# A change to a kernel

A Trainium2 kernel in Tile. Each change is traced through the code before it is run; then its result is given, and at the end why.

## The inputs

From the reference program:

~~~python
D_MODEL = 1024
BATCH = 1
SEQ = 512
DEPTH = 1
D_MIX = D_MODEL
D_LRU = D_MIX // 2
LRU_BLOCKS = 8
LRU_BLOCK = D_LRU // LRU_BLOCKS
CONV_WIDTH = 4
LRU_C = 8.0
N_HEADS = 8
N_KV_HEADS = 2
GQA_GROUP = N_HEADS // N_KV_HEADS
HEAD_DIM = (D_MIX - D_LRU) // N_HEADS
D_ATTN = N_HEADS * HEAD_DIM
WINDOW = 128
BLOCK_Q = 128
D_FF = 2816
RMS_EPS = 1e-6
D_IN = 2 * D_LRU + (N_HEADS + 2 * N_KV_HEADS) * HEAD_DIM
MASK_VALUE = -1e30
kernel_name = "hybrid_rglru_swa_sink_macaron"
_drawn_inputs = setup_inputs
def setup_inputs(seed: int = 0) -> dict:
    key = jax.random.key(seed)
    ks = jax.random.split(key, 32)
    f32 = jnp.float32
    def nrm(k, shape, scale):
        return jax.random.normal(k, shape, f32) * scale
    def gain(k, n):
        return 1.0 + 0.05 * jax.random.normal(k, (DEPTH, n), f32)
    u = jax.random.uniform(ks[13], (DEPTH, D_LRU), f32, 0.9, 0.999)
    return {
        "x": jax.random.normal(ks[0], (BATCH, SEQ, D_MODEL), f32),
        "ffn1_pre_g": gain(ks[1], D_MODEL),
        "ffn1_w_gu": nrm(ks[2], (DEPTH, D_MODEL, 2 * D_FF), D_MODEL ** -0.5),
        "ffn1_w_down": nrm(ks[3], (DEPTH, D_FF, D_MODEL), D_FF ** -0.5),
        "ffn1_post_g": gain(ks[4], D_MODEL),
        "mix_pre_g": gain(ks[5], D_MODEL),
        "w_in": nrm(ks[6], (DEPTH, D_MODEL, D_IN), D_MODEL ** -0.5),
        "conv_w": nrm(ks[7], (DEPTH, CONV_WIDTH, D_LRU), CONV_WIDTH ** -0.5),
        "conv_b": nrm(ks[8], (DEPTH, D_LRU), 0.01),
        "w_rg": nrm(ks[9], (DEPTH, LRU_BLOCKS, LRU_BLOCK, LRU_BLOCK), LRU_BLOCK ** -0.5),
        "b_rg": nrm(ks[10], (DEPTH, D_LRU), 0.01),
        "w_ig": nrm(ks[11], (DEPTH, LRU_BLOCKS, LRU_BLOCK, LRU_BLOCK), LRU_BLOCK ** -0.5),
        "b_ig": nrm(ks[12], (DEPTH, D_LRU), 0.01),
        "lru_lambda": jnp.log(u) - jnp.log1p(-u),
        "sinks": nrm(ks[14], (DEPTH, N_HEADS), 1.0),
        "g_lru_out": gain(ks[15], D_LRU),
        "g_attn_out": gain(ks[16], D_ATTN),
        "w_o": nrm(ks[17], (DEPTH, D_MIX, D_MODEL), D_MIX ** -0.5),
        "mix_post_g": gain(ks[18], D_MODEL),
        "ffn2_pre_g": gain(ks[19], D_MODEL),
        "ffn2_w_gu": nrm(ks[20], (DEPTH, D_MODEL, 2 * D_FF), D_MODEL ** -0.5),
        "ffn2_w_down": nrm(ks[21], (DEPTH, D_FF, D_MODEL), D_FF ** -0.5),
        "ffn2_post_g": gain(ks[22], D_MODEL),
    }
def setup_inputs(seed=0):
    import zlib
    import numpy as np
    out = dict(_drawn_inputs(seed))
    spreads = {}
    factors = {'conv_b': 2.778, 'b_rg': 39.638, 'b_ig': 28.127, 'ffn2_post_g': 3.582}
    for name, (base, spread) in spreads.items():
        noise = np.random.default_rng([zlib.crc32(name.encode()), seed]).standard_normal(out[name].shape)
        drawn = base * np.exp(spread * noise) if base else spread * noise
        out[name] = __import__('jax').numpy.asarray(drawn.astype(out[name].dtype))
    for name, factor in factors.items():
        out[name] = (out[name] * factor).astype(out[name].dtype)
    return out
~~~

## The kernel

This version passes the check below. Parts that the changes do not touch are left out, as marked.

~~~python
from contextlib import ExitStack
import concourse.bass as bass
import concourse.tile as tile
from concourse import mybir
from concourse.masks import make_identity
from concourse._compat import with_exitstack
F32 = mybir.dt.float32
F32R = mybir.dt.float32r
U8 = mybir.dt.uint8
AF = mybir.ActivationFunctionType
ALU = mybir.AluOpType
AX = mybir.AxisListType
P = 128
T = 512
NB = T // P
D = 1024
KD = D // P
F = 2816
FC = F // P
C = 512
KC = C // P
HD = 64
# ... lines 23 to 29 stand in the diff
CLASSIC1, CLASSIC2 = 4, 6
SEVEN_DOWN1, SEVEN_DOWN2 = (4, 16), (6, 18)
PUMPS = [(2, 1)] * 8 + [(1, 1), (1, 0), (4, 0)]
FILLS = {1: 4, 2: 5, 4: 5, 5: 5, 7: 5}
WARM = 6
AHEAD = 4
LATE = 3
ROWS = [
    ("ffn1_post_g", KD), ("mix_pre_g", KD), ("mix_post_g", KD), ("ffn2_pre_g", KD),
    ("conv_w", 4 * KC), ("conv_b", KC), ("b_rg", KC), ("b_ig", KC), ("lru_lambda", KC),
    ("g_lru_out", KC), ("g_attn_out", KC),
]
class Weights:
    def __init__(self):
        self.raws, self.tiles, self.left, self.units = [], {}, [], []
        self.loaded = self.rounded = self.split = self.taken = 0
        self.ready, self.todo, self.owed = {}, [], []
    def raw(self, load):
        self.raws.append(load)
        self.left.append(0)
        return len(self.raws) - 1
    def unit(self, raw, cast, low, pre=None):
        self.units.append((raw, cast, low, pre))
        self.left[raw] += 1
    def load(self, n=1):
        for _ in range(n):
            self.load_one()
    def load_one(self):
        if self.loaded < len(self.raws):
            self.tiles[self.loaded] = self.raws[self.loaded]()
            self.loaded += 1
    def round(self):
        if self.rounded < len(self.units):
            raw, cast, _, pre = self.units[self.rounded]
            if pre:
                pre()
            self.ready[self.rounded] = cast(self.tiles[raw])
            self.rounded += 1
    def fill(self, n, early=False):
        while self.split < min(self.taken + n, len(self.units)):
            if self.rounded == self.split:
                self.round()
            raw, _, low, _ = self.units[self.split]
            low(self.tiles[raw], *self.ready[self.split])
            self.split += 1
            self.left[raw] -= 1
            if not self.left[raw]:
                if self.owed:
                    self.owed.pop(0)()
# ... lines 79 to 82 left out
    def later(self, n, fn, *args):
        self.todo.append((self.taken + n, fn, args))
    def take(self, ahead=AHEAD):
        self.fill(1 + ahead, ahead >= AHEAD)
        self.taken += 1
        todo, self.todo = self.todo, []
        for i, fn, args in todo:
            if i <= self.taken:
                fn(*args)
            else:
                self.todo.append((i, fn, args))
        return self.ready.pop(self.taken - 1)
@with_exitstack
def tile_layer(ctx: ExitStack, tc: tile.TileContext, out: bass.AP, **ins: bass.AP):
    nc = tc.nc
    pe, dve, act, pool, sync = nc.tensor, nc.vector, nc.scalar, nc.gpsimd, nc.sync
    const = ctx.enter_context(tc.tile_pool(name="const", bufs=1))
    big = ctx.enter_context(tc.tile_pool(name="big", bufs=1))
    wpool = ctx.enter_context(tc.tile_pool(name="wpool", bufs=1))
    tmp = ctx.enter_context(tc.tile_pool(name="tmp", bufs=2))
    small = ctx.enter_context(tc.tile_pool(name="small", bufs=4))
    psum = ctx.enter_context(tc.tile_pool(name="psum", bufs=8, space=bass.MemoryType.PSUM))
    hbm = ctx.enter_context(tc.tile_pool(name="hbm", bufs=1, space=bass.MemoryType.DRAM))
    E = mybir.EngineType
    ctx.enter_context(tc.manual_schedule(engines={E.PE, E.DVE, E.Activation, E.Pool, E.SP}))
    ALL = slice(0, T)
    HALF = [slice(0, T // 2), slice(T // 2, T)]
    HALF_D = [slice(0, T), slice(T, D)]
    def bank(name):
# ... lines 112 to 117 stand in the diff
    w1, w2, w_in, w_o = ins["ffn1_w_gu"], ins["ffn2_w_gu"], ins["w_in"], ins["w_o"]
    def load_raw(srcs, nk, w, name):
        raw = wpool.tile([P, nk * w], F32, tag="raw", name=f"raw_{name}", bufs=NRAW).rearrange("p (k c) -> p k c", k=nk)
        o = 0
        for src in srcs:
            n = src.shape[1]
            sync.dma_start(raw[:, :, o:o + n], src.rearrange("(k p) c -> p k c", p=P))
# ... lines 125 to 137 left out
    def w_tiles(nk, c, name):
        return (wpool.tile([P, nk, c], F32R, tag="whi", name=f"whi_{name}", bufs=NWS),
                wpool.tile([P, nk, c], F32R, tag="wlo", name=f"wlo_{name}", bufs=NWS))
    def add_unit(r, part, nk, c, name, low=dve):
        def two(t, like):
            return t.rearrange("p k (i d) -> p k i d", i=2) if len(like.shape) == 4 else t
        def cast(raw):
            x, (hi, lo) = part(raw), w_tiles(nk, c, name)
            for ks in shared.parts if low is shared else [slice(0, nk)]:
                act.copy(two(hi, x)[:, ks], x[:, ks])
            return hi, lo
        def take_low(raw, hi, lo):
            x = part(raw)
# ... lines 151 to 155 left out
    def add_cols(src, c, nk, name, r0=0, low=(dve, dve)):
        return add_pair([src[0, r0 * P:(r0 + nk) * P, c * P:(c + 2) * P]], nk, f"{name}{c}_", low)
# ... lines 158 to 163 left out
    def add_quad(w_gu, f, name):
        half = slice(0, D // 2), slice(D // 2, D)
        srcs = [[w_gu[0, ks, o + f * P:o + (f + 2) * P] for o in (0, F)] for ks in half]
        rx, ry = (W.raw(lambda i=i: load_raw(srcs[i], 4, 4 * P, f"{name}{'xy'[i]}{f}_")) for i in range(2))
        gate, up = slice(0, 2 * P), slice(2 * P, 4 * P)
        a, c, b, d = (rx, gate), (rx, up), (ry, gate), (ry, up)
        def of(block):
            return W.tiles[block[0]][:, :, block[1]]
        def unit(block, n, pre=None):
            def cast(raw):
                assert ry < W.loaded
                hi, lo = w_tiles(4, 2 * P, f"{name}{n}{f}_")
# ... lines 176 to 189 left out
    def add_octo(w_gu, f, name):
        def srcs(half, q):
            r = half * (D // 2) + q * 2 * P
            return [w_gu[0, r:r + 2 * P, o + f * P:o + (f + 4) * P] for o in (0, F)]
        rx, ry = ([W.raw(lambda half=half, q=q: load_raw(srcs(half, q), 2, 8 * P, f"{name}{'xy'[half]}{f}{q}_")) for q in range(2)] for half in range(2))
        gate, up = slice(0, T), slice(T, 2 * T)
        def of(block):
            return W.tiles[block[0]][:, :, block[1]]
        def unit(block, n, pre=None):
            def cast(raw):
                hi, lo = w_tiles(2, T, f"{name}{n}{f}_")
# ... lines 201 to 216 left out
    def add_seven_down(wd, f, name):
        rx, ry = (W.raw(lambda i=i: load_raw([wd[0, (f + k) * P:(f + k + 2) * P, HALF_D[i]] for k in (0, 2)], 2, D, f"{name}{'yx'[i]}d{f}_")) for i in (1, 0))
        first, second = HALF_D
        b11, b21, b12, b22 = (ry, first), (ry, second), (rx, first), (rx, second)
# ... lines 221 to 245 left out
    for g, (f0, f1) in enumerate(GROUPS1):
# ... lines 247 to 284 left out
    for f0, f1 in GROUPS2:
# ... lines 286 to 341 left out
    half_g = const.tile([P, KD], F32, name="half_g")
    nsink = const.tile([P, 8], F32, name="nsink")
    def colrange(name):
        lo, n = col_of[name]
# ... lines 346 to 348 left out
    def make_cols():
# ... lines 350 to 352 left out
        dve.tensor_scalar(half_g, colrange("ffn1_post_g"), 0.5, None, op0=ALU.mult)
        dve.tensor_scalar(nsink, sinks, -1.0, None, op0=ALU.mult)
    def mm3(ps, w, k, x, start, stop):
        (hi, lo), (xh, xl) = w, x
        pe.matmul(ps, hi[:, k, :], xh, start=start, stop=False)
        pe.matmul(ps, hi[:, k, :], xl, start=False, stop=False)
        pe.matmul(ps, lo[:, k, :], xh, start=False, stop=stop)
# ... lines 360 to 367 left out
    def k_high(ws, banks, xs, sl, ks):
        for k in ks:
            xh = xs[k][0][:, sl]
            for (hi, lo), ps in zip(ws, banks):
                pe.matmul(ps[:, sl], hi[:, k, :], xh, start=k == 0, stop=False)
                pe.matmul(ps[:, sl], lo[:, k, :], xh, start=False, stop=False)
    def k_low(ws, banks, xs, sl):
        n = len(xs)
        for (hi, lo), ps in zip(ws, banks):
# ... lines 377 to 382 left out
    class InvRms:
        def __init__(self, accs, mean, half, name, eps=eps):
            self.accs, self.mean, self.half, self.name, self.eps = accs, mean, half, name, eps
        def stats(self):
            self.ps = ps = bank(f"rms_{self.name}")
            for i in range(2):
                b = 2 * self.half + i
# ... lines 390 to 404 left out
    def stream():
        xs = [wpool.tile([P, 4 * T], F32, tag="raw", name=f"xT{i}", bufs=NRAW) for i in range(2)]
        return xs, [x[:, c * T:(c + 1) * T] for x in xs for c in range(4)]
    x_tiles, xT = stream()
    xT_hbm = [hbm.tile([P, 4 * T], F32, name=f"xT_hbm{i}") for i in range(2)]
    def x_parts(name):
        return [(t2k(f"xh_{name}{c}", F32R), t2k(f"xl_{name}{c}", F32R)) for c in range(KD)]
# ... lines 412 to 415 left out
    class Next:
        def __init__(self, name, pre=None, gain=None, dealt=False):
# ... lines 418 to 421 left out
            self.acc = tmp.tile([P, T], F32, tag="acc", name=f"acc_n{name}", bufs=3)
            self.rms = [InvRms([self.acc], mean_d, h, f"n{name}{h}") for h in range(2)]
            self.R = None
# ... lines 425 to 428 left out
        def sum_squares(self, h):
            sl = HALF[h]
            for c in range(KD):
                if c == 0:
                    act.activation(self.acc[:, sl], xT[c][:, sl], AF.Square)
                else:
                    sq = square(xT[c][:, sl], sl, f"n{self.name}{c}{h}")
                    (dve if h else pool).tensor_add(self.acc[:, sl], self.acc[:, sl], sq)
        def stats(self):
            for h in range(2):
                self.rms[h].stats()
        def spread(self):
            if self.R is None:
                self.R = big.tile([P, T], F32, tag="R", name=f"R_{self.name}")
                for h in range(2):
                    act.copy(self.R[:, HALF[h]], self.rms[h].spread())
        def sums(self, k):
            n = f"{self.name}{k}"
            xa, xb, t13, t24 = (wt(f"{s}_{n}") for s in ("xa", "xb", "ta", "tb"))
            b11 = t2k(f"b11_{n}", F32R)
            highs = [t2k(f"{s}h_{n}", F32R) for s in ("b2", "t13", "t24")]
            l, r = HALF
            dealt = (lambda t: t.rearrange("p (t b) -> p b t", b=NB)) if self.dealt else lambda t: t
            for x, c in ((xa, k), (xb, k + 4)):
                dve.scalar_tensor_tensor(x.rearrange("p (b t) -> p b t", b=NB) if self.dealt else x, dealt(xT[c]), self.gain(c), dealt(self.R), op0=ALU.mult, op1=ALU.mult)
            act.copy(b11[:, l], xa[:, l])
            dve.tensor_sub(t13[:, l], xa[:, r], xa[:, l])
            dve.tensor_sub(t13[:, r], xb[:, r], xa[:, r])
            dve.tensor_sub(t24[:, l], xb[:, r], t13[:, l])
            dve.tensor_sub(t24[:, r], xb[:, l], t24[:, l])
            for h, x in zip(highs, (xb, t13, t24)):
                act.copy(h, x)
            self.made = n, xa, b11, highs, (xb, t13, t24)
        def lows(self, k):
            n, xa, b11, highs, xs = self.made
            l, r = HALF
            dve.tensor_sub(b11[:, r], xa[:, l], b11.bitcast(F32)[:, l])
            self.t["b11", k] = b11[:, l], b11[:, r]
            for s, h, x, names in zip(("b2", "t13", "t24"), highs, xs, (("b21", "b22"), ("t1", "t3"), ("t2", "t4"))):
                lo = t2k(f"{s}l_{n}", F32R)
# ... lines 469 to 471 left out
    class Residual:
        def __init__(self, name, gain):
            self.name, self.gain, self.two = name, gain, False
            self.ys = [None] * KD
            self.acc, self.acc2 = (tmp.tile([P, T], F32, tag="acc", name=f"acc{i}_{name}", bufs=3) for i in "ab")
            self.rms = [InvRms([self.acc2], mean_d, h, f"{name}{h}") for h in range(2)]
        def chunk(self, c, ps, part=None, eng=pool, first=None):
            if part is not None:
                (dve.tensor_sub if c >= KD // 2 else dve.tensor_add)(part, ps, part)
            else:
                part = t2k(f"y_{self.name}{c}")
                dve.tensor_copy(part, ps)
            self.ys[c] = part
            self.two = self.two or eng is not pool
            acc = self.acc if eng is pool else self.acc2
            if (c == 0) if first is None else first:
                act.activation(acc, part, AF.Square)
            else:
                eng.tensor_add(acc, acc, square(part, ALL, f"{self.name}{c}"))
        def late(self, c, ps, part, h):
            sl = HALF[h]
            if part is not None:
                self.ys[c] = part
                (dve.tensor_sub if c >= KD // 2 else dve.tensor_add)(part[:, sl], ps[:, sl], part[:, sl])
            else:
                if self.ys[c] is None:
                    self.ys[c] = t2k(f"y_{self.name}{c}")
                dve.tensor_copy(self.ys[c][:, sl], ps[:, sl])
        def late_square(self, c, h):
            self.sq = square(self.ys[c][:, HALF[h]], HALF[h], f"{self.name}{c}{h}")
        def late_add(self, h, first):
            sl = HALF[h]
            if first and not self.two:
                dve.tensor_add(self.acc2[:, sl], self.acc[:, sl], self.sq)
                return
            if first:
                dve.tensor_add(self.acc2[:, sl], self.acc2[:, sl], self.acc[:, sl])
            dve.tensor_add(self.acc2[:, sl], self.acc2[:, sl], self.sq)
        def scale(self, c, h, bc):
            y = self.ys[c][:, HALF[h]]
            dve.scalar_tensor_tensor(y, y, self.gain(c), bc, op0=ALU.mult, op1=ALU.mult)
        def add(self, c, h):
            sl = HALF[h]
            (pool if c % 2 else dve).tensor_add(xT[c][:, sl], self.ys[c][:, sl], xT[c][:, sl])
    def boundary(res, late, xs, parts, nxt, name):
        for i, (c, w) in enumerate(late):
            b = product(w, xs, HALF[0], f"{name}y{c}0")
            res.late(c, b, parts and parts[c], 0)
            res.late_square(c, 0)
            res.late_add(0, i == 0)
            W.fill((2, 3, 3)[i])
        def steps(ks, h, bc):
            for k in ks:
                res.scale(k, h, bc)
            for k in ks:
                res.add(k, h)
# ... lines 528 to 530 left out
        def spread(h):
            bcs[h] = res.rms[h].spread()
# ... lines 533 to 536 left out
        hooks = [{}, {n // 2: res.rms[0].stats, n // 2 + 1: lambda: W.fill(4)}, {0: spread_a}]
        for i, (c, w) in enumerate(late):
            b = product(w, xs, HALF[1], f"{name}y{c}1", hooks[i])
            if i == LATE - 1:
                for k in (2, 3):
                    res.scale(k, 0, bcs[0])
                res.add(2, 0)
                res.add(3, 0)
                res.late_add(1, False)
            res.late(c, b, parts and parts[c], 1)
            if i == LATE - 1:
                nxt.high(2, 0)
            res.late_square(c, 1)
# ... lines 550 to 560 left out
        banks = [bank(f"{name}n{i}") for i in range(4)]
# ... lines 562 to 585 left out
    class Hidden:
# ... lines 587 to 612 left out
        def form(self, name, x):
            self.high(name, x)
            self.low(name)
        def seven_left(self, f, x, second):
            self.blocks[second, 0] = x
            self.form("a12" if second else "a11", x)
        def seven_right(self, f, x, second):
            self.blocks[second, 1] = x
            a11, a21 = self.blocks[0, 0], self.blocks[0, 1]
            if not second:
                s3 = wt(f"s3{self.name}{f}")
                dve.tensor_sub(s3, a11, a21)
                self.form("s3", s3)
                return
            a12, a22 = self.blocks[1, 0], x
            s1, s2, s4 = (wt(f"{s}{self.name}{f}") for s in ("s1", "s2", "s4"))
            dve.tensor_sub(s1, a22, a21)
            dve.scalar_tensor_tensor(s2, s1, -1.0, a11, op0=ALU.mult, op1=ALU.subtract)
            for name, y in (("a22", a22), ("s1", s1), ("s2", s2)):
                W.later(1, self.high, name, y)
            def last_sum():
                dve.scalar_tensor_tensor(s4, s2, -1.0, a12, op0=ALU.mult, op1=ALU.subtract)
                self.high("s4", s4)
                self.low("s1")
            self.steps = [lambda: self.low("s2"), last_sum, lambda: self.low("s4"), lambda: self.low("a22")]
        def quad(self, f, last, ahead, seven_down=False, beside=lambda i: None):
            n = f"{self.name}{f}"
            l, r = HALF
            hs = None if seven_down else [(t2k(f"hh{n}{j}", F32R), t2k(f"hl{n}{j}", F32R)) for j in range(2)]
            def seven(b, form, first, ahead=AHEAD):
                hi, lo = W.take(ahead)
                for j in range(2):
                    o, js = b[:, HALF[j]], slice(j * P, (j + 1) * P)
                    for k in range(4):
                        xh, xl = self.nxt.t[form, k]
                        for i, (w, x) in enumerate(((hi, xh), (hi, xl), (lo, xh))):
                            pe.matmul(o, w[:, k, js], x, start=first and i + j + k == 0, stop=k == 3 and i == 2, skip_group_check=True)
            def low_parts(x, h):
                if seven_down:
                    (self.seven_right if h else self.seven_left)(f, x, last)
                    return
                def own(t):
                    return t.rearrange("p (t b) -> p b t", b=NB)[:, 2 * h:2 * h + 2] if self.nxt.dealt else t[:, HALF[h]]
# ... lines 656 to 662 left out
            def last_half():
                dve.tensor_mul(g1, g1, u4)
            A, D, B = (bank(f"{s}{n}") for s in "adb")
            p1, p7, u4 = (wt(f"{s}{n}") for s in ("p1", "p7", "u4"))
            u2, g1 = ((t2k if seven_down else wt)(f"{s}{n}") for s in ("u2", "g1"))
            seven(A, "b11", True)
# ... lines 669 to 673 left out
            act.copy(u2, A)
# ... lines 675 to 683 left out
            dve.tensor_add(u2, u2, D)
            dve.tensor_mul(u2, p1, u2)
            W.later(1, low_parts, u2, 0)
            beside(5)
            seven(A, "b22", False, ahead)
            act.activation(g1, A, AF.Silu)
            if last:
                last_half()
                low_parts(g1, 1)
            else:
                W.later(1, last_half)
                W.later(2, low_parts, g1, 1)
            if not seven_down:
                for j in range(2):
                    self.hs[f + j] = hs[j]
        def octo(self, f, beside):
# ... lines 700 to 703 left out
            h_hbm = hbm.tile([4 * P, T], F32, name=f"h_{n}")
            def seven(b, form, first, i):
                for q in range(2):
                    hi, lo = W.take()
                    for tb in range(2):
                        blk = slice(tb * P, (tb + 1) * P)
                        for k in range(2):
                            xh, xl = self.nxt.t[form, 2 * q + k]
                            for j, (x, w) in enumerate(((xh, hi), (xl, hi), (xh, lo))):
# ... lines 713 to 717 left out
            def turned(xs, h):
                for tb, x in enumerate(xs):
                    dve.transpose(z.rearrange("p (j n b) -> p b j n", n=32, b=NB)[:, 2 * h + tb], x.rearrange("p (j n) -> p j n", n=32))
                def put():
                    for i in range(4):
                        sync.dma_start(h_hbm[:, i * P:(i + 1) * P].rearrange("(j a) n -> a j n", a=32), z[32 * i:32 * (i + 1)].rearrange("p (j n) -> p j n", n=P))
                if h:
# ... lines 725 to 734 stand in the diff
            seven(A, "b11", True, 0)
            each(act.copy, B, A)
            seven(Dd, "t3", True, 1)
            each(act.copy, p7, Dd)
            seven(A, "t2", False, 2)
            each(act.copy, u2, A)
# ... lines 741 to 746 left out
            each(add, u2, Dd)
            each(mul, u2, p1)
            W.later(1, turned, u2, 0)
            seven(A, "b22", False, 6)
            each(silu, g1, A)
            W.later(1, each, mul, g1, u4)
            W.later(1, turned, g1, 1)
            return h_hbm
# ... lines 755 to 763 stand in the diff
                self.seven_left(f, x[0, 0], 0)
            return {2: [fetch], 3.5: [begin], 4.5: [lambda: self.seven_right(f, x[0, 1], 0)], 5: [lambda: self.seven_left(f, x[1, 0], 1)],
                    5.5: [lambda: self.seven_right(f, x[1, 1], 1)], 6: [lambda: self.steps.pop(0)()]}
        def fetched(self, f, h_hbm):
            for c in range(f, f + 4):
                x = t2k(f"hx{self.name}{c}")
                sync.dma_start(x, h_hbm[(c - f) * P:(c - f + 1) * P])
                self.u[c] = x
        def classic(self, n, banks, extra, ahead=AHEAD):
            xs, nxt = self.nxt.xs, self.nxt
            extra = dict(extra)
# ... lines 775 to 777 left out
            for f in range(2, n):
                pg = product(W.take(ahead), xs, name=f"pg{self.name}{f}", hooks={4: nxt.stats} if f == 2 and nxt.R is None else {})
# ... lines 780 to 794 left out
                pu = product(W.take(ahead), xs, name=f"pu{self.name}{f}")
# ... lines 796 to 800 left out
            return [self.hs.pop(f) for f in range(n)]
        def chunks(self, f0, f1, ahead=AHEAD):
            for f in range(f0, f1, 2):
                self.quad(f, f == f1 - 2, ahead if f == f1 - 2 else AHEAD)
            return [self.hs.pop(f) for f in range(f0, f1)]
        def last_chunks(self, f, h_hbm, extra):
            self.fetched(f, h_hbm)
            todo = list(range(f, f + 4))
            self.quad(f + 4, True, AHEAD, beside=lambda i: (extra.get(i, lambda: None)(), self.split(todo.pop(0)) if i > 1 else None))
            return [self.hs.pop(c) for c in range(f, f + 6)]
        def seven_forms(self, f):
            self.forms, self.blocks = {}, {}
            for i in (0, 1):
                self.quad(f + 2 * i, i, AHEAD, True)
            return self.forms
    def seven_down(hid, f, one, part, forms=None):
        forms = forms or hid.seven_forms(f)
        A, B, Dd, E_ = ([bank(f"y{s}{hid.name}{f}{i}") for i in range(2)] for s in "abde")
        for banks, form, blocks in ((A, "a11", []), (Dd, "s3", [(1, 1)]), (B, "a12", [(0, 0)]), (A, "s2", [(1, 0)]),
                                    (E_, "s4", [(0, 1)]), (Dd, "a22", [(1, 0)]), (A, "s1", [(1, 1), (0, 1)])):
            one(banks, W.take(), forms[form], form in ("a11", "s3", "s4"))
            if form == "a11":
                for i in range(2):
                    act.copy(B[i], A[i])
            if hid.steps:
                hid.steps.pop(0)()
            for i in range(2 if form != "a11" else 0):
                st = t2k("stage")
                act.copy(st, banks[i])
                for half, dh in blocks:
                    o = part(half, dh, i)
                    pool.dma_start(o, st.rearrange("p (a b) -> p a b", a=2) if len(o.shape) == 3 else st, accum_op=ALU.add)
    n1 = Next("a", gain=lambda c: g1[:, c:c + 1], dealt=True)
    ssx = const.tile([P, 2 * NB], F32, name="ssx")
    g1 = const.tile([P, KD], F32, name="g1")
    def turn_early():
        tp = [bank(f"xtp{c}0") for c in (0, 2)]
        for i in range(2):
# ... lines 839 to 849 left out
    def turned_high(h, c, tp, eng=act):
        for j in range(2):
            x, g = n1.xs[c + j], g1[:, c + j:c + j + 1]
            if eng is act:
# ... lines 854 to 856 left out
    def turned_low(h, c, tp):
        for j in range(2):
            x_low(n1.xs[c + j], tp[:, HALF[j]], g1[:, c + j:c + j + 1], HALF[h])
# ... lines 860 to 864 left out
        (hi, lo), sl = ws[j], slice(4 * i, 4 * i + 4)
        return hi[:, sl, :], lo[:, sl, :], first_raw[(0, F)[j], i]
    def first_hi(j, i):
        hi, lo, raw = piece(j, i)
        act.copy(hi, raw)
    def first_lo(j, i, eng=dve):
        hi, lo, raw = piece(j, i)
        eng.tensor_sub(lo, raw, hi.bitcast(F32))
    class InvRmsX(InvRms):
        def early(self):
            b = 4 * self.half
# ... lines 876 to 890 left out
    dve.tensor_copy(g1, g1_ps[:, :KD])
    spin(6)
    banks = [bank(f"a_first{i}") for i in range(4)]
    def passes(js, ks, part=0, xpart=0, stop=False):
        for j in js:
            for k in ks:
                pe.matmul(banks[j][:, HALF[0]], ws[j][part][:, k, :], n1.xs[k][xpart][:, HALF[0]],
                          start=k == 0 and part == xpart, stop=stop and k == KD - 1)
# ... lines 899 to 924 left out
    ws += [W.take(0) for _ in range(2)]
# ... lines 926 to 930 left out
    for b in range(NB):
# ... lines 932 to 947 left out
    n1.sums(0)
# ... lines 949 to 951 left out
    n1.sums(1)
    n1.lows(1)
    make_cols()
    def decay_factor():
        lam = colrange("lru_lambda")
        def s4(name):
            return const.tile([P, KC], F32, name=name)
        nabs = s4("nabs")
        dve.tensor_scalar(nabs, lam, -1.0, None, op0=ALU.mult)
        dve.tensor_tensor(nabs, nabs, lam, op=ALU.min)
        z = s4("z")
        act.activation(z, nabs, AF.Exp)
        s = s4("s")
# ... lines 965 to 967 left out
        s2 = s4("s2")
        dve.tensor_mul(s2, s, s)
        q = s4("q")
# ... lines 971 to 974 left out
        ka = s4("ka")
        dve.tensor_scalar(ka, lam, 0.0, LRU_C, op0=ALU.min, op1=ALU.mult)
        dve.scalar_tensor_tensor(ka, q, -2.0 * LRU_C, ka, op0=ALU.mult, op1=ALU.add)
        nka = s4("nka")
        dve.tensor_scalar(nka, ka, -1.0, None, op0=ALU.mult)
        return ka, nka
    gw, home = {}, []
    v4 = lambda t: t.rearrange("p (a b) -> p a b", a=NB)
    up8 = t2k("up8", U8).rearrange("p (a b) -> p a b", a=NB)
    up8f = up8.rearrange("p a b -> p (a b)")
    def load_gates():
        for nm in ("w_rg", "w_ig"):
            t = t2k(f"bd_{nm}").rearrange("p (a b) -> p a b", a=KC)
            pool.memset(t, 0.0)
            src = ins[nm][0].rearrange("(c j) i o -> j i c o", j=2)
            for j in range(2):
                sync.dma_start(t[j * HD:(j + 1) * HD, :, j * HD:(j + 1) * HD], src[j])
            gw[nm] = t
    def split_gates():
        for nm, w in gw.items():
            hi, lo = (t2k(f"{p}_{nm}", F32R).rearrange("p (a b) -> p a b", a=KC) for p in ("hi", "lo"))
            act.copy(hi, w)
# ... lines 997 to 1003 stand in the diff
        pool.affine_select(v4(upf), v4(neg), pattern=[[0, NB], [1, P]], base=0, channel_multiplier=-1, compare_op=ALU.is_gt, fill=0.0)
        pool.memset(neg, MASK_VALUE)
# ... lines 1006 to 1012 stand in the diff
    def by_channels(banks, w, h, first):
        (hi, lo), (hh, hl_) = w, h
        for m in range(4):
            o, ms = banks[m // 2][:, HALF[m % 2]], slice(m * P, (m + 1) * P)
            for k in range(2):
                js = HALF[k]
                for i, (a, x) in enumerate(((hi, hh), (hi, hl_), (lo, hh))):
                    pe.matmul(o, a[:, k, ms], x[:, js], start=first and i + k + m % 2 == 0, stop=k == 1 and i == 2, skip_group_check=True)
    def lend(tiles):
        for x, h in zip(tiles, xT_hbm):
            pool.dma_start(h, x)
    def give_back():
        tiles, xT[:] = stream()
        for x, h in zip(tiles, xT_hbm):
            pool.dma_start(x, h)
        return tiles
    parts = [None] * KD
    late, h_hbm, decay = [], {}, []
    for g, (f0, f1) in enumerate(GROUPS1):
        if g:
            h_hbm[f0] = hid.octo(f0, hid.seven_forms_of(before, h_hbm[before]) if g > 1 else {2: [lambda: decay.append(decay_factor())]})
            if g > 1:
                seven_down(hid, before, by_channels, lambda half, dh, i: in_hbm[2 * dh + i][:, half], hid.forms)
            if f1 == FC:
                W.owed = [lambda: None] * 2
            before = f0
            if f1 < FC:
                continue
            xs = hid.last_chunks(f0, h_hbm[f0], {})
            ka, nka = decay[0]
# ... lines 1043 to 1048 stand in the diff
        for c in range(KD):
            if f1 == FC and c == 0:
                load_gates()
            if f1 == FC and c == 0:
                neg = masks()
            if f1 == FC and c == 1:
                for i in range(5, KD):
                    parts[i] = t2k(f"yp_a{i}")
                    sync.dma_start(in_halves(parts[i]), in_hbm[i // 2][:, :, i % 2])
            if f1 == FC and c == 1:
                preload(AF.Sqrt)
                x_tiles[:] = give_back()
            if f1 == FC and c == 3:
                split_gates()
            if f1 == FC and c >= KD - LATE:
                late.append((c, W.take(0)))
                W.fill(3)
                continue
            if c == 0:
                two = [W.take(), W.take()]
                pair_banks = [bank(f"ya{g}{i}") for i in range(2)]
                for k, x in enumerate(xs):
                    for w, b in zip(two, pair_banks):
                        mm3(b, w, k, x, k == 0, k == len(xs) - 1)
            b = pair_banks[c] if c < 2 else product(W.take(), xs, name=f"ya{g}{c}")
            if g == 0 and c in (0, 1, 3, 4):
                (n1.sums if c in (0, 3) else n1.lows)(2 + c // 3)
            if g == 0:
                st = t2k("stage")
                act.activation(st, b, AF.Copy, scale=-1.0 if c >= KD // 2 else 1.0)
                pool.dma_start(in_hbm[c // 2][:, :, c % 2], in_halves(st))
                if c == 4:
                    lend(x_tiles)
                    W.load(2)
            else:
                res.chunk(c, b, parts[c])
    mx = Next("mx", "mix_pre_g")
    xl_banks = boundary(res, late, xs, parts, mx, "a")
    def in_product(name, hooks=(), ahead=AHEAD):
        return product(W.take(ahead), mx.xs, name=name, hooks=hooks)
    def scaled(t, b):
        dve.tensor_mul(t, b, R)
        return t
    xcs, th, rs_, us_ = [], [], [], []
    def conv_in(ci, b):
        xp = wt(f"xp{ci}", T + 4)
        dve.memset(xp[:, :4], 0.0)
        dve.tensor_mul(xp[:, 4:], b, R)
        return xp
    def conv(c0, xps):
        for j in range(2):
            ci = c0 + j
            xcs.append(t2k(f"xc{ci}"))
            act.activation(xcs[ci], xps[ci][:, 4:], AF.Identity, bias=col("conv_b", ci), scale=col("conv_w", 3 * KC + ci))
        for w in range(3):
            for j in range(2):
                ci = c0 + j
                dve.scalar_tensor_tensor(xcs[ci], xps[ci][:, 1 + w:1 + w + T], col("conv_w", w * KC + ci), xcs[ci], op0=ALU.mult, op1=ALU.add)
    def lru_gates(ci):
        pr, pi = bank(f"rg{ci}"), bank(f"ig{ci}")
        for ps, nm in ((pr, "w_rg"), (pi, "w_ig")):
            mm3(ps, gw[nm], ci, xc_parts[ci], True, True)
        r = t2k(f"r{ci}")
# ... lines 1112 to 1116 left out
        t = t2k(f"th{ci}")
        act.activation(t, r, AF.Tanh, scale=nka[:, ci:ci + 1])
        rs_.append(r)
        us_.append(u)
        th.append(t)
    xc_parts = {}
    def split_xc(ci):
        xh, xl = wt(f"xch{ci}", T, F32R), wt(f"xcl{ci}", T, F32R)
        act.copy(xh, xcs[ci])
        pool.tensor_sub(xl, xcs[ci], xh.bitcast(F32))
        xc_parts[ci] = xh, xl
    pk = in_product("pk", {4: mx.stats}, 2)
    W.fill(3)
    mx.spread()
    R = mx.R
    xps = [conv_in(ci, b) for ci, b in enumerate(xl_banks)]
    k0, q0 = home[0][:, :P], home[0][:, T:2 * T]
    def in_parts(b, first, name, low=dve):
        x = scaled(wt(name), b)
        dve.tensor_copy(first, x[:, :P])
        xh, xl = t2k(f"{name}h", F32R), t2k(f"{name}l", F32R)
        act.copy(xh, x)
        low.tensor_sub(xl, x, xh.bitcast(F32))
        return xh, xl
    conv(0, xps)
    split_xc(0)
    kT = in_parts(pk, k0, "kT", pool)
    pv = in_product("pv")
    vT = scaled(wt("vT"), pv)
    conv(2, xps)
    qT = []
    for j in range(4):
        b = in_product(f"pq{j}")
        if j < KC - 1:
            split_xc(j + 1)
        lru_gates(j)
        qT.append(in_parts(b, q0[:, j * P:(j + 1) * P], f"qT{j}", deferred if j == 3 else dve))
        if j == 0:
            vt = bank("vt")
            for b in range(NB):
                pe.transpose(vt[:, b * P:(b + 1) * P], vT[:, b * P:(b + 1) * P], ident)
            v = t2k("v")
            dve.tensor_copy(v, vt)
    preload(AF.Exp)
    GC, GA = 0.7978845608028654, 0.044715
    Gs = {}
    todo = []
    def later(i, fn, *args):
        todo.append((i, fn, args))
    def run_due(i):
        nonlocal todo
        due, todo = [t for t in todo if t[0] <= i], [t for t in todo if t[0] > i]
        for _, fn, args in due:
# ... lines 1170 to 1178 left out
    def gelu_d(ci):
        G = t2k(f"G{ci}")
        dve.scalar_tensor_tensor(G, gqs[ci], 1.0, gts[ci], op0=ALU.add, op1=ALU.mult)
        Gs[ci] = G
    def fill_steps():
        for ci in range(KC):
            w = W.take(2)
# ... lines 1186 to 1190 left out
            if ci < KC - 1:
# ... lines 1192 to 1198 left out
    def pump(n):
        for _ in range(n):
# ... lines 1201 to 1217 left out
    ssq = const.tile([P, NB], F32, name="ssq")
# ... lines 1219 to 1239 left out
    def scores(b, n):
# ... lines 1241 to 1256 left out
        nm = small.tile([P, 4], F32, tag="nm", name=f"nm{b}{n}")
        dve.scalar_tensor_tensor(nm, mx_, -scale, nsink[:, 4 * n:4 * n + 4], op0=ALU.mult, op1=ALU.min)
# ... lines 1259 to 1261 left out
    def exps(b, n):
        heads, nm, es = unit[b, n]
# ... lines 1264 to 1273 left out
    def turn_p(b, n):
# ... lines 1275 to 1282 left out
        if b > 0:
            pp = wt(f"pp{b}{n}")
            pool.affine_select(v4(pp), v4(pa), pattern=[[0, NB], [-1, P]], base=0, channel_multiplier=1, compare_op=ALU.is_gt, fill=0.0)
        pool.affine_select(v4(pa), v4(pa), pattern=[[0, NB], [1, P]], base=0, channel_multiplier=-1, compare_op=ALU.is_ge, fill=0.0)
        unit[b, n] = pa, pp
    def values(b, n):
# ... lines 1289 to 1302 left out
        yn = t2k(f"yn{b}")
        h8 = lambda t: t.rearrange("p (h d) -> p h d", h=8)
        dve.tensor_mul(h8(yn), h8(po), rden.unsqueeze(2).to_broadcast([P, 8, HD]))
        yns.append(yn)
        sum_of = lambda: act.activation(wt(f"junk{b}"), yn, AF.Square, accum_out=ssq[:, b:b + 1])
        if b < NB - 1:
# ... lines 1309 to 1311 left out
    rat = const.tile([P, NB], F32, name="rat")
    def root_rms(bs):
        act.activation(rat[:, bs], ssq[:, bs], AF.Sqrt, bias=eps, scale=1.0 / C)
    def invert_rms(bs):
        dve.reciprocal(rat[:, bs], rat[:, bs])
        for b in range(NB)[bs]:
# ... lines 1318 to 1321 left out
    units = [(b, n) for b in range(NB) for n in range(2)]
    for ci in range(KC):
# ... lines 1324 to 1326 left out
    for now in range(n_units + 2):
# ... lines 1328 to 1343 left out
        if now == 5:
            for ci in range(KC):
                root(ci)
            preload(AF.Exp)
        if now == 6:
            for ci in range(KC):
# ... lines 1350 to 1352 left out
        if now == n_units:
# ... lines 1354 to 1356 left out
            root_rms(slice(0, NB - 1))
    root_rms(slice(NB - 1, NB))
    invert_rms(slice(0, NB - 1))
    invert_rms(slice(NB - 1, NB))
    pump(100)
    ysp = [None] * KD
    scan(1)
    run_due(n_units + 1)
    gelu_b(KC - 2)
    gts[KC - 1] = scaled(wt(f"gt{KC - 1}"), gts[KC - 1])
    tps = [bank(f"atp{ci}") for ci in range(KC)]
    for ci, tp in enumerate(tps):
        for b in range(NB):
            pe.transpose(tp[:, b * P:(b + 1) * P], yns[b][:, ci * P:(ci + 1) * P], ident)
        ysp[ci + KC] = t2k(f"yah{ci}", F32R), t2k(f"yal{ci}", F32R)
        x_high(ysp[ci + KC], tp, col("g_attn_out", ci), ALL)
        if ci == 2:
            gqs[KC - 1] = square(gts[KC - 1], ALL, f"g{KC - 1}", (GC * GA) ** 0.5)
            for i in (0, 1):
                x_low(ysp[i + KC], tps[i], col("g_attn_out", i), ALL)
            gelu_b(KC - 1)
            preload(AF.Exp)
    for ci in (2, 3):
        gelu_c(ci)
    for ci in (2, 3):
        x_low(ysp[ci + KC], tps[ci], col("g_attn_out", ci), ALL)
    accl = tmp.tile([P, T], F32, tag="acc", name="acc_lru", bufs=3)
# ... lines 1384 to 1390 left out
    for ci in (0, 2, 1, 3):
        pool.tensor_mul(hl[ci], hl[ci], Gs[ci] if ci in Gs else gts[ci])
    for ci in (2, 3):
        gated(ci)
    for ci in range(KC):
# ... lines 1396 to 1398 left out
    res = Residual("r2", lambda c: col("mix_post_g", c))
    EARLY = KD - LATE
    def wo_attn(cs):
        ks = range(KC, KD)
        for k in ks:
            for c in cs:
                for part in ws[c]:
                    pe.matmul(banks[c], part[:, k, :], ysp[k][0], start=k == KC and part is ws[c][0], stop=False)
        for c in cs:
            for k in ks:
                pe.matmul(banks[c], ws[c][0][:, k, :], ysp[k][1], start=False, stop=False)
    ws, banks = [], []
    for c in range(EARLY):
        ws.append(W.take(0))
        banks.append(bank(f"wo{c}"))
# ... lines 1414 to 1420 left out
        if c == EARLY - 2:
            bcs = [l.spread() for l in lrms]
            for ci in range(KC):
                for h in range(2):
                    dve.tensor_mul(hl[ci][:, HALF[h]], hl[ci][:, HALF[h]], bcs[h])
                y = t2k(f"ylh{ci}", F32R), t2k(f"yll{ci}", F32R)
                x_high(y, hl[ci], col("g_lru_out", ci), ALL)
                x_low(y, hl[ci], col("g_lru_out", ci), ALL)
                ysp[ci] = y
    for k in (0, 1):
        for c in range(EARLY):
            mm3(banks[c], ws[c], k, ysp[k], False, False)
    for c in range(EARLY):
        for k in (2, 3):
            mm3(banks[c], ws[c], k, ysp[k], False, k == 3)
        res.chunk(c, banks[c], None, pool if c < 3 else dve, c in (0, 3))
        if c == 1:
            W.fill(3)
    late = [(c, W.take(0)) for c in range(EARLY, KD)]
    n2 = Next("f2", "ffn2_pre_g")
    banks = boundary(res, late, ysp, None, n2, "m")
    hid = Hidden("b", n2)
    def mm3_out(ps, h, tb, w, k, cs, start, stop):
        (hh, hl_), (hi, lo) = h, w
# ... lines 1445 to 1449 left out
    def turn_back(c):
        z = t2k(f"z{c}")
# ... lines 1452 to 1455 left out
    parts = {(tb, dh): hbm.tile([P, T], F32, name=f"yp_b{tb}{dh}") for tb in range(NB) for dh in range(2)}
    def by_tokens(banks, w, h, first):
        (hi, lo), (hh, hl_) = w, h
# ... lines 1459 to 1464 left out
    for g, (f0, f1) in enumerate(GROUPS2[:-1]):
        if g:
            if g == 1:
                W.later(4, W.load, 2)
            seven_down(hid, f0, by_tokens, lambda half, dh, i: parts[2 * half + i, dh])
# ... lines 1470 to 1472 left out
        for dh in range(2):
# ... lines 1474 to 1481 left out
            for tb in range(NB):
                st = t2k("stage")
                act.activation(st, ybanks[tb], AF.Copy, scale=-1.0 if dh else 1.0)
                pool.dma_start(parts[tb, dh], st)
    f0, f1 = GROUPS2[-1]
    in_hbm, parts = parts, {}
    for tb in range(NB):
        for dh in range(2):
# ... lines 1490 to 1494 left out
        x = wpool.tile([P, 2 * D], F32, tag="raw", name=f"x_rows{i}", bufs=NRAW)
# ... lines 1496 to 1500 left out
    for dh in range(2):
# ... lines 1502 to 1510 left out
    for tb in range(NB):
        end = tb == NB - 1
        pieces = [(0, 0, T)] + ([(1, 0, T // 2), (1, T // 2, T)] if end else [(1, 0, T)])
        banks = [bank(f"ybl{tb}{i}") for i in range(len(pieces))]
# ... lines 1515 to 1520 left out
        for i, f in steps:
            dh, c0, c1 = pieces[i]
# ... lines 1523 to 1541 left out
        for i, (dh, c0, c1) in enumerate(pieces):
# ... lines 1543 to 1567 left out
~~~

## The check

Each version is built for the chip and then run in the instruction-level simulator with its race detector on. The run must end, and the outputs must be finite and agree with the reference within bounds. A version can fail by a data race, a semaphore race, a deadlock, NaN or inf, wrong values, a read of memory that it has not written, or a refusal by the build. The simulator fills memory that was never written with NaN and refuses most reads of bytes that still belong to an earlier tile. Tile gives a tile its slot at its first write; tiles of one tag take their slots in the order in which the code first writes them, while other ready work may be reordered; a deadlock over slots is found when the kernel is built.

## Change 1, to the kernel above

~~~diff
--- before.py
+++ after.py
@@ -23,7 +23,7 @@
 EPS = 1e-6
 LRU_C = 8.0
 MASK_VALUE = -1e30
-NT2K = 42
+NT2K = 38
 NW = 8
 NWS = 6
 NRAW = 5
@@ -112,6 +112,8 @@
         return psum.tile([P, T], F32, tag="bank", name=name)
     def t2k(name, dt=F32):
         return big.tile([P, T], dt, tag="t2k", name=name, bufs=NT2K)
+    def wide(name):
+        return big.tile([P, NB * T], F32, tag="z", name=name, bufs=2)
     def wt(name, w=T, dt=F32):
         return tmp.tile([P, w], dt, tag="w", name=name, bufs=NW)
     W = Weights()
@@ -725,10 +727,10 @@
                     W.later(1, put)
             def pair(make, name):
                 return [make(f"{name}{n}{tb}") for tb in range(2)]
-            z = big.tile([P, NB * T], F32, tag="z", name=f"z{n}", bufs=1)
+            z = wide(f"z{n}")
             A, Dd, B = (pair(bank, s) for s in "adb")
             p1, p7, u4 = (pair(wt, s) for s in ("p1", "p7", "u4"))
-            u2, g1 = (pair(t2k, s) for s in ("u2", "g1"))
+            u2, g1 = pair(lambda nm: tmp.tile([P, T], F32, tag="acc", name=nm, bufs=3), "u2"), pair(t2k, "g1")
             silu = lambda o, x: act.activation(o, x, AF.Silu)
             add = lambda o, x: dve.tensor_add(o, o, x)
             mul = lambda o, x: dve.tensor_mul(o, o, x)
@@ -755,9 +757,10 @@
         def seven_forms_of(self, f, h_hbm):
             x = {}
             def fetch():
+                z = wide(f"hx{self.name}{f}")
                 for s in range(2):
                     for h in range(2):
-                        x[s, h] = t2k(f"hx{self.name}{f}{s}{h}")
+                        x[s, h] = z[:, (2 * s + h) * T:(2 * s + h + 1) * T]
                         sync.dma_start(x[s, h].rearrange("p (j n) -> p j n", j=2), h_hbm[2 * s * P:2 * (s + 1) * P, HALF[h]].rearrange("(j p) n -> p j n", p=P))
             def begin():
                 self.forms, self.blocks = {}, {}
@@ -997,7 +1000,7 @@
             pool.tensor_sub(lo, w, hi.bitcast(F32))
             gw[nm] = hi, lo
     def masks():
-        home.append(big.tile([P, NB * T], F32, tag="z", name="home", bufs=1))
+        home.append(wide("home"))
         neg = home[0][:, 2 * T:3 * T]
         upf = wt("upf")
         pool.memset(neg, 1.0)
@@ -1006,7 +1009,6 @@
         dve.tensor_copy(up8f, upf)
         return neg
     hid = Hidden("a", n1)
-    res = Residual("r1", lambda c: half_g[:, c:c + 1])
     in_hbm = [hbm.tile([P, 2, 2, T // 2], F32, name=f"yp_a{i}") for i in range(KD // 2)]
     def in_halves(t):
         return t.rearrange("p (a b) -> p a b", a=2)
@@ -1043,6 +1045,7 @@
         else:
             xs = hid.classic(f1, banks, {})
         if f1 == FC:
+            res = Residual("r1", lambda c: half_g[:, c:c + 1])
             for c in range(5):
                 parts[c] = t2k(f"yp_a{c}")
                 sync.dma_start(in_halves(parts[c]), in_hbm[c // 2][:, :, c % 2])
~~~

### Trace

1. The diff, hunk by hunk.
   - `NT2K = 42` becomes 38: the `t2k` tag loses four [P, T] fp32 slots, 8 KiB a partition.
   - `wide(name)`: tag `z`, [P, 2048] fp32, two slots where there was one, 8 KiB more.
   - `octo`: `z` comes from `wide`; the `u2` pair moves from `t2k` to tag `acc` (three slots); `g1` stays in `t2k`.
   - `seven_forms_of.fetch`: four `t2k` tiles become four T-wide slices of one `wide` tile.
   - `masks`: `home` comes from `wide`.
   - `res = Residual("r1", ...)` moves from before the group loop to the `f1 == FC` branch.

2. Space. Four slots of 2048 bytes leave and one of 8192 bytes arrives, so the sum is unchanged. The new `u2` tiles have the shape of the other `acc` tiles, [P, T] F32. Nothing grows.

3. Is `res` read before its new assignment? Its uses are `res.chunk(c, b, parts[c])`, in the `else` of `if g == 0`, and `boundary(res, late, ...)` after the loop. Groups with `g > 0` and `f1 < FC` hit `continue`, so `chunk` runs only in the last group, after the new line. `half_g` is written by `make_cols()` earlier. That closes it.

4. Tag `acc`, three slots. Each octo writes two `u2` tiles with `each(act.copy, u2, A)`, and their last reader is `turned(u2, 0)`, queued one take later by `W.later(1, turned, u2, 0)`. The next octo's copies come after that in program order. `acca_r1` is first written in the last group and `accb_r1` in `boundary`, both after the last octo's `turned`. At most two `u2` tiles and no residual accumulator are live together, and `acc_nmx` follows. The `u2` operands are SBUF tiles used by ACT copy and DVE arithmetic and transpose, all legal. The tag holds.

5. Tag `z`, two slots. With first writes by code order the sequence is z(first octo), hx, z, hx, z, hx, z, home. The second octo's `fetch` sits at key 2. `put` of the first z was queued two takes after its octo ended, so it was issued within the first takes of the next octo, before the fetch that reads `h_hbm`. The second z is written only from step 6 on, when the first z has been read by `put`. Does an hx tile outlive the next fetch? Its last readers are `last_sum` (a12) and `low("a22")`, popped in `seven_down`, before the next octo starts. Each new tile therefore waits only on instructions earlier in program order. `home` comes after `last_chunks`, whose `fetched` reads what `put` wrote.

6. Slices of hx. `x[s, h] = z[:, (2s+h)*T : +T]` gives 0:512, 512:1024, 1024:1536 and 1536:2048. Each is filled by its own DMA through `rearrange("p (j n) -> p j n", j=2)`, 2 x 256 columns, as before. `seven_left(f, x[0, 0], 0)` reads the same name after that DMA, and Tile orders read after write. No unwritten bytes.

7. `t2k` during the octos, with 38 slots. `sums` and `lows` give each k one b11, three highs and three lows: 7 x 4 = 28, live until the last quad. At the end of a middle octo the forms a11, s3 and a12 (two tiles each, on the visible pattern of high and low), the highs of a22, s1 and s2 and the low of s2 make 10. The sum is 38, and the `g1` pair makes 40. Does that deadlock? PE is not held by `g1`: the next matmuls are `seven_down`'s a11, whose weights were filled ahead by `take`. Octo holds six of the eight banks, so two are free. a11's two tiles are released by PE alone, and 38 is met exactly. Later `low` and `stage` writes follow the release of `g1`, s3 and a12. The count is tight but has an exit.

8. `t2k` in group 0. During `classic`: 16 for `n1.xs`, 14 forms and up to 6 hidden tiles, 36. The last pair is written after the last product. In the c loop: 28 forms plus 8 `hs` is 36, which leaves two stages. This fits.

9. `t2k` at the first boundary: 12 `xs`, 8 parts, 4 gate tiles and up8 make 25. `nxt.high(2, 0)` is issued after the last product that reads `xs`, so the 16 of `mx.xs` mostly arrive after 12 leave. This also fits.

10. `t2k` in the mixer, which the diff did not lighten at all. `mx.xs` is 16 (`x_parts`: two per chunk). D_IN is 14 chunks: 4 from the boundary, pk, pv and 4 pq, so four more products of `mx.xs` must come from `fill_steps`, and the 16 stay live past the q loop. Live when j = 3 reaches `act.copy(xh, x)` in `in_parts`:
    - `mx.xs` 16
    - `up8` 1, written in `masks` and not yet consumed
    - `xc` or the `u` that replaces it, 4
    - `kTh` and `kTl`, 2
    - `v` 1, written at j = 0
    - `r` 4 and `th` 4, kept in `rs_` and `th`
    - `qT0` to `qT2`, 6

    The four gate tiles are gone after `lru_gates(3)`. The sum is 38, and `qT3h` is the 39th. Its low, `deferred`, is the 40th. With 42 slots both fit; with 38 the ACT copy has no slot.

11. Is there an exit as in step 7? Something must be released without ACT. `r`, `th` and `u` are consumed at `root(ci)` and the scans, in the unit loop or after it. `kT`, `qT` and `v` wait for `scores` and `values`, which need ACT's `exps`. `mx.xs` frees only after the fourth product of `fill_steps`; `take`'s four units ahead may already hold those weights. Under `manual_schedule` PE runs in order, however, and `pump` interleaves those products with scores and transposes that need `qT3` and ACT's exponentials. The `pump` and `fill_steps` bodies are partly left out, as is the line that makes `u`, so a one-slot error in the count is possible.

12. FFN2's quads: 28 forms plus 6 form tiles, 2 raw, 3 highs and 1 low make 40. PE's a11 brings that to 38, so the phase is borderline in the same way as step 7.

13. Weighing. The `z`, `acc` and `res` changes close in program order, so no race or stale read is expected from them. The fault most likely to be met is slot exhaustion: the four slots were taken from a tag that the mixer fills to about 40, while the savings lie only in the FFN1 octos. The forecast is a circular wait on `t2k` slots, found when the kernel is built. The main doubt is the unseen lines of the mixer.

Verdict before the run: it deadlocks (chance of passing: 40 in 100).

### Result

The version deadlocked.

~~~text
DeadlockException: Deadlock detected!
Tile qT3h_4370 (needed by I-4372, InstTensorCopy from kernel.py::1141) is waiting for a slot of tag 't2k' of pool 'big' (bufs=38); all of that tag's slots are held by kTh_4093, kTl_4094, qT0h_4198, qT0l_4199, qT1h_4262, qT1l_4263, qT2h_4317, qT2l_4318, r0_4188, r1_4252, r2_4307, r3_4360, th0_4193, th1_4257, th2_4312, th3_4365, up8_588, v_4207, xc0_4076, xc1_4078, xc2_4137, xc3_4139, xh_mx0_3507, xh_mx1_3509, xh_mx2_3511, xh_mx3_3513, xh_mx4_3515, xh_mx5_3517, xh_mx6_3519, xh_mx7_3521, xl_mx0_3508, xl_mx1_3510, xl_mx2_3512, xl_mx3_3514, xl_mx4_3516, xl_mx5_3518, xl_mx6_3520, xl_mx7_3522.
Tile raw_wo6__4821 (needed by I-4822, InstDMACopy from kernel.py::126) is waiting for a slot of tag 'raw' of pool 'wpool' (bufs=5); all of that tag's slots are held by raw_wo0__4210, raw_wo2__4322, raw_wo4__4490, xT0_3401, xT1_3402.
If the tiles on a line above must be live at the same time, raise bufs= for their tag or give some of them another tag.
  line 1567, in kernel: with _tile.TileContext(nc) as tc:
~~~

## Trying a fix

Step 10 found this fault. Its 38 tiles are the holders that the message's `t2k` line (bufs=38) names, `kTh` to `xl_mx7`, and `qT3h` is the 39th, at I-4372. Four slots must return, best as second-`z` slices, with the same relief in FFN2.

~~~diff
--- before.py
+++ after.py
@@ -113,6 +113,6 @@
     def t2k(name, dt=F32):
         return big.tile([P, T], dt, tag="t2k", name=name, bufs=NT2K)
-    def wide(name):
-        return big.tile([P, NB * T], F32, tag="z", name=name, bufs=2)
+    def wide(name, dt=F32):
+        return big.tile([P, NB * T], dt, tag="z", name=name, bufs=2)
     def wt(name, w=T, dt=F32):
         return tmp.tile([P, w], dt, tag="w", name=name, bufs=NW)
@@ -425,4 +425,5 @@
             self.rms = [InvRms([self.acc], mean_d, h, f"n{name}{h}") for h in range(2)]
             self.R = None
+            self.held = []
         def high(self, c, h):
             x_high(self.xs[c], xT[c][:, HALF[h]], col(self.pre, c), HALF[h])
@@ -448,6 +449,11 @@
             n = f"{self.name}{k}"
             xa, xb, t13, t24 = (wt(f"{s}_{n}") for s in ("xa", "xb", "ta", "tb"))
-            b11 = t2k(f"b11_{n}", F32R)
-            highs = [t2k(f"{s}h_{n}", F32R) for s in ("b2", "t13", "t24")]
+            if not self.dealt and not self.held:
+                self.held = [wide(f"{s}_{self.name}", F32R) for s in ("b11", "b2h")]
+            if self.dealt:
+                b11, b2h = t2k(f"b11_{n}", F32R), t2k(f"b2h_{n}", F32R)
+            else:
+                b11, b2h = (z[:, k * T:(k + 1) * T] for z in self.held)
+            highs = [b2h] + [t2k(f"{s}h_{n}", F32R) for s in ("t13", "t24")]
             l, r = HALF
             dealt = (lambda t: t.rearrange("p (t b) -> p b t", b=NB)) if self.dealt else lambda t: t
@@ -1135,8 +1141,13 @@
     xps = [conv_in(ci, b) for ci, b in enumerate(xl_banks)]
     k0, q0 = home[0][:, :P], home[0][:, T:2 * T]
+    kq_wide = wide("kq", F32R)
     def in_parts(b, first, name, low=dve):
         x = scaled(wt(name), b)
         dve.tensor_copy(first, x[:, :P])
-        xh, xl = t2k(f"{name}h", F32R), t2k(f"{name}l", F32R)
+        at = {"kT": 0, "qT0": 2}.get(name)
+        if at is None:
+            xh, xl = t2k(f"{name}h", F32R), t2k(f"{name}l", F32R)
+        else:
+            xh, xl = (kq_wide[:, (at + i) * T:(at + i + 1) * T] for i in range(2))
         act.copy(xh, x)
         low.tensor_sub(xl, x, xh.bitcast(F32))
~~~

With `kT` and `qT0` in the second `z` slot, 34 tiles are held before `qT3h` and 36 after its low; both pairs live until late scores, so the relief lasts. In FFN2 the `b11` and `b2h` forms take both `z` slots after `home`, leaving 20 forms in `t2k` instead of 28. Space is unchanged. The risk is a left-out line that builds more tiles before two sums exist, or that needs whole tiles. Chance of passing: 77 in 100.

The patched version passed the check.

The pass confirms that the four `kT` and `qT0` tiles in the second `z` slot end the wait; the patched version was not run on a chip. It cures the fault and keeps the whole change. "Four slots must return" goes beyond what is shown: step 10 counts 40 tiles against 38, so two were short at that point. The FFN2 hunk rests partly on left-out lines, and no run tested it alone.

## Why change 1 failed

A first write needs a free slot of its tag, and a tile keeps its slot until its last access, read or write, has finished; the message states the first half. Under `manual_schedule` ACT keeps its program order, so it stops at the copy, while the holders' remaining readers come later in program order. Readers on other engines free nothing either: every holder still had its slot when the build stopped. Which wait holds each of them lies partly in left-out lines. Before the change the same 40 tiles had 42 slots, which protected the copy. The `raw` line is likely a consequence.

On a chip. The build stops while the instructions are being ordered, so no program exists and nothing reaches a chip.

The trace in hindsight. The forecast was right, and step 10 decided it: its count and its first tile without a slot are those of the message. Step 11 looked for an exit through left-out lines, and its doubt that "a one-slot error in the count is possible" is settled: there was none. Step 7's "tight but has an exit" also leaned on unseen lines; the build got past the octos, which bears it out, and past step 9's boundary. Step 12's borderline in FFN2 was not reached in the failing version, and the patched version moves eight form tiles out of `t2k` there, so it stays untested.

To carry over. When a shared tag loses slots, recount its live tiles in every phase that uses the tag, and above all in phases where the change moved nothing out; here that was the mixer, at 40 against 38. Then look for a release that does not depend on the blocked instruction: an excess over the slots deadlocks only where there is none, and step 7 reached the same count with an exit.
